# A change to a kernel

A Trainium2 kernel in Tile for eight cores. Each change is traced through the code before it is run; then its result is given, and at the end why.

## The inputs

From the reference program:

~~~python
D_MODEL = 2048
BATCH = 1
SEQ = 512
DEPTH = 1
GRID_W = 64
R_HEADS = 16
R_HEAD_DIM = 64
R_WIDTH = R_HEADS * R_HEAD_DIM
DECAY_LORA = 64
ICLR_LORA = 64
A_Q_HEADS = 16
A_KV_HEADS = 4
A_HEAD_DIM = 64
A_GROUP = A_Q_HEADS // A_KV_HEADS
A_WIDTH = A_Q_HEADS * A_HEAD_DIM
A_KV_WIDTH = A_KV_HEADS * A_HEAD_DIM
AXIS_DIM = A_HEAD_DIM // 2
Q_BLOCK = 128
ROPE_THETA = 10000.0
N_BRANCHES = 2
NORM_EPS = 1e-6
GN_EPS = 64e-5
SHIFT_SIZES = (R_WIDTH, R_WIDTH, R_WIDTH, 2 * DECAY_LORA, 2 * ICLR_LORA)
SHIFT_WIDTH = 3 * R_WIDTH + 2 * DECAY_LORA + 2 * ICLR_LORA
REST_SIZES = (R_WIDTH, A_WIDTH, A_KV_WIDTH, A_KV_WIDTH, A_WIDTH, N_BRANCHES * D_MODEL)
D_IN = SHIFT_WIDTH + 2 * R_WIDTH // 2 * 1 + 2 * A_WIDTH + 2 * A_KV_WIDTH + N_BRANCHES * D_MODEL - R_WIDTH + R_WIDTH // 1 * 0
kernel_name = "hybrid_rwkv7_axial_gqa_gated_block"
_first_inputs = setup_float32
_narrow_inputs = setup_float32
~~~

The reference program's inputs, by name, type and shape, before any split over the cores:

~~~text
x: bfloat16 [1, 512, 2048]
norm_g: bfloat16 [1, 2048]
w_in: bfloat16 [1, 2048, 11008]
shift_mu: bfloat16 [1, 2, 3328]
w0: bfloat16 [1, 2, 1024]
w_up: bfloat16 [1, 2, 64, 1024]
a0: bfloat16 [1, 2, 1024]
a_up: bfloat16 [1, 2, 64, 1024]
k_k: bfloat16 [1, 1024]
k_a: bfloat16 [1, 1024]
r_k: bfloat16 [1, 1024]
gn_w: bfloat16 [1, 1024]
gn_b: bfloat16 [1, 1024]
q_norm_g: bfloat16 [1, 64]
k_norm_g: bfloat16 [1, 64]
w_branch_rwkv: bfloat16 [1, 1024, 2048]
w_branch_attn: bfloat16 [1, 1024, 2048]
w_out: bfloat16 [1, 2048, 2048]
final_norm_g: bfloat16 [2048]
~~~

## The kernel

This version passes the check below. Parts that the changes do not touch are left out, as marked.

~~~python
from contextlib import ExitStack, nullcontext
import numpy as np
import ml_dtypes
import concourse.bass as bass
import concourse.tile as tile
from concourse import mybir
from concourse.libnrt import PhysicalAddress
from concourse.masks import make_identity
from concourse.kernels.custom_comms.operand import get_peer_info
from concourse.replica_groups import logical_to_physical_core_id
BF = mybir.dt.bfloat16
F32 = mybir.dt.float32
U16 = mybir.dt.uint16
ACT = mybir.ActivationFunctionType
ALU = mybir.AluOpType
AX = mybir.AxisListType
ALL = ("core_a", "core_b", "hbm")
GROUPS = [list(range(8))]
T, D, KT = 512, 2048, 16
NC4 = 12
KDEC = float(np.exp(-0.5))
def input_shard_spec():
# ... lines 23 to 36 left out
    }
def _constants():
    p = np.arange(128)
    ident = np.eye(128)
    blockones = (p[:, None] // 64 == p[None, :] // 64).astype(np.float64)
    center = ident - blockones / 64.0
    perm = np.zeros((128, 128))
# ... lines 44 to 47 left out
    dup = low * (p[:, None] == p[None, :] % 64)
    dperm = np.concatenate([perm[:, 0:64], perm[:, 0:64]], axis=1) * low
    ones64 = low * np.ones((128, 128))
# ... lines 51 to 54 left out
        before = (q[:, None] < f[None, :]) if d == 0 else (q[:, None] > f[None, :])
        upto = before | (q[:, None] == f[None, :])
        after = (q[:, None] > f[None, :]) if d == 0 else (q[:, None] < f[None, :])
# ... lines 58 to 68 left out
def kernel(tc, ins, outs):
    nc = tc.nc
    V, A, G, PE, SP = nc.vector, nc.scalar, nc.gpsimd, nc.tensor, nc.sync
# ... lines 72 to 78 left out
    with stack:
        sb = stack.enter_context(tc.sbuf_pool(name="sb", bufs=1))
# ... lines 81 to 83 left out
        ptp = stack.enter_context(tc.psum_pool(name="ptp", bufs=1))
        def S(shape, name, dt=BF, tag=None, bufs=None):
            if tag is None:
                return sb.tile(shape, dt, name=name)
            return sb.tile(shape, dt, name=name, tag=tag, bufs=bufs)
        def aux(shape, dt=F32):
            return axp.tile(shape, dt, name="aux", tag="aux")
        def mmt():
            return mmp.tile([128, T], F32, name="mm", tag="mm")
        def att(shape, dt=F32):
            return atp.tile(shape, dt, name="att", tag="att")
# ... lines 95 to 102 left out
        ET = mybir.EngineType
        phase1 = ExitStack()
        phase1.enter_context(tc.manual_schedule(engines={ET.SP, ET.PE, ET.Activation, ET.DVE}))
        def after(bi, other):
            tc.add_manual_dep(bi.ins, getattr(other, "ins", other).name, mybir.DependencyInfo(
                mybir.DependencyClass.Sync, mybir.DependencyReason.DATA), reason="dma order")
# ... lines 109 to 111 left out
        gate = [None]
        def loadw(name, parts, eng=SP):
            n = sum(c for _, c in parts)
            t = S([128, KT, n], name, tag="c4", bufs=NC4)
            o = 0
            for col, c in parts:
                bi = eng.dma_start(out=t[:, :, o:o + c],
                                   in_=w_in[0, :, bass.ds(col, c)].rearrange("(k p) c -> p k c", p=128))
                if gate[0] is not None:
                    after(bi, gate[0])
                o += c
            return t
        def load2(name, rows, nk=KT, eng=SP):
            ts = []
            for i in range(nk // 8):
                t = S([128, 8, 256], f"{name}{i}", tag="c4", bufs=NC4)
                bi = eng.dma_start(out=t[:], in_=rows[i * 1024:(i + 1) * 1024].rearrange("(k p) c -> p k c", p=128))
                if gate[0] is not None:
                    after(bi, gate[0])
                ts.append(t)
            return ts
# ... lines 133 to 136 left out
        A.dma_start(out=xw[64:65, :], in_=x[0, bass.ds((pid * 64 + (T - 1)) % T, 1), :])
        A.dma_start(out=xw[65:66, :], in_=x[0, bass.ds((pid * 64 + 64) % T, 1), :])
# ... lines 139 to 145 left out
        G.dma_start(out=prow2[0:2, :], in_=ins["w0"][0])
        G.dma_start(out=prow2[2:4, :], in_=ins["a0"][0])
        for i, nm in enumerate(["k_k", "k_a", "r_k", "gn_w", "gn_b"]):
            G.dma_start(out=prow2[4 + i:5 + i, :], in_=ins[nm][0:1, :])
        for j, nm in enumerate(["q_norm_g", "k_norm_g"]):
            G.dma_start(out=prow2[9 + j:10 + j, :].rearrange("o (e c) -> o e c", e=2),
                        in_=ins[nm][0:1, :].unsqueeze(1).to_broadcast([1, 2, 64]))
        G.dma_start(out=upw[:, 0, :], in_=ins["w_up"][0].rearrange("d r c -> (d r) c"))
        G.dma_start(out=upw[:, 1, :], in_=ins["a_up"][0].rearrange("d r c -> (d r) c"))
        epsx = S([128, 1], "epsx", F32)
# ... lines 156 to 187 left out
        NQ = 4
        hq = [S([128, 8, KT // NQ, 64], f"hq{i}") for i in range(NQ)]
# ... lines 190 to 192 left out
        PAT = "R p f -> S p R f"
        cc1 = phase1.enter_context(tc.collective(replica_groups=GROUPS, shared_outs=[t[:] for t in hq + [lall, oa_all] + or_all], sems=NQ + 4))
        for q in range(NQ):
            kq = KT // NQ
            cc1.remote_dma_broadcast_einops(hq[q][:].rearrange("p r k t -> p r (k t)"),
                                            hown[:, q * kq:(q + 1) * kq, :].rearrange("p k t -> p (k t)"),
                                            remote_sem=cc1.sems[q], repeat=PAT)
            cc1.wait_inc(cc1.sems[q], 16, acquire=[hq[q][:]])
        gate[0] = cc1.last_trigger
        w_r = loadw("w_r", [(pid * 128, 128)])
        def proj(ps, w, r0=0, nr=8, c0_=0, cn=128, run=1):
            for k in range(KT):
                wk = w[k // 8][:, k % 8, c0_:c0_ + cn] if isinstance(w, list) else w[:, k, c0_:c0_ + cn]
                with tc.high_priority() if k % run else nullcontext():
                    PE.matmul(ps.rearrange("p (r t) -> p r t", t=64), wk, hq[k // kq][:, r0:r0 + nr, k % kq, :],
                              start=(k == 0), stop=(k == KT - 1))
# ... lines 209 to 217 left out
        par = S([128, 21], "par", F32)
        pp = att([128, 10], BF)
        PE.transpose(pp[:], prow[:], ident0[0:10, 0:10])
        V.tensor_copy(par[:, 0:10], pp[:])
        def pc(i):
            return par[:, i:i + 1]
        c0 = S([128, 5], "c0", F32)
# ... lines 225 to 242 left out
        ident, blockones, center, perm = (cb[:, i * 128:(i + 1) * 128] for i in range(4))
        dup, dperm, ones64 = (cb[:, i * 128:(i + 1) * 128] for i in range(4, 7))
        m0 = 7 * 128
        maskT = [cb[:, m0 + 192 * d: m0 + 192 * d + 128] for d in range(2)]
        maskN = [cb[:, m0 + 192 * d + 128: m0 + 192 * d + 192] for d in range(2)]
# ... lines 248 to 255 left out
        rb, kb, vb = shb
        v3 = lambda t: t[:].rearrange("p (n t) -> p n t", t=64)
        def shift(j, ps):
            A.activation(sh[j][:], ps[:], ACT.Copy, scale=c0[:, j:j + 1])
            V.scalar_tensor_tensor(sh[j][:, 1:T], ps[:, 0:T - 1], pc(j), sh[j][:, 1:T], ALU.mult, ALU.add)
            V.scalar_tensor_tensor(shb[j][:, 0:T - 1], ps[:, 1:T], pc(3 + j), sh[j][:, 0:T - 1], ALU.mult, ALU.add)
            V.tensor_copy(shb[j][:, T - 1:T], sh[j][:, T - 1:T])
        lws, thas, cums, E1, e2s, ar, bt, kt_, keff = [], [], [], [], [], [], [], [], []
# ... lines 264 to 272 left out
        qg8 = S([128, 1], "qg8", F32)
# ... lines 274 to 288 left out
        w_q = loadw("w_q", [(pid * 128 + 4352, 128)])
        kvh = pid // 2
        w_kv = loadw("w_kv", [(kvh * 64 + 5376, 64), (kvh * 64 + 5632, 64)])
        cs = S([128, 2 * T], "cs", F32, tag="PTc", bufs=1)
        after(SP.dma_start(out=cs[:], in_=cs_d[:, :]), gate[0])
        cosT, sinT = cs[:, 0:T], cs[:, T:2 * T]
# ... lines 295 to 305 left out
        inv = [S([128, T], f"inv{i}", F32, tag="f2", bufs=8) for i in range(3)]
# ... lines 307 to 353 left out
        w_zr = loadw("w_zr", [(pid * 128 + 3328, 128)])
        w_za = loadw("w_za", [(pid * 128 + 5888, 128)])
        w_ga = load2("w_ga", w_in[0, :, bass.ds(pid * 256 + 8960, 256)])
        w_gr = load2("w_gr", w_in[0, :, bass.ds(pid * 256 + 6912, 256)])
# ... lines 358 to 361 left out
        after(SP.dma_start(out=xo[:], in_=x[0, :, bass.ds(pid * 256, 256)].rearrange("(i p) c -> p i c", p=128)), gate[0])
        gf = S([128, 256], "gf")
        after(SP.dma_start(out=gf[:], in_=ins["final_norm_g"][:].unsqueeze(0).to_broadcast([128, 256])), gate[0])
        vt = S([128, 4, 128], "vt")
        RW = [S([128, 2, 2, 4, 2, 64], f"RW{d}", tag="rw4", bufs=4) for d in range(2)]
        RH = [t[:, 0] for t in RW]
        WUs = [t[:, 1] for t in RW]
        btt = [S([128, 4, 128], f"btt{d}") for d in range(2)]
        ktt = [S([128, 4, 128], f"ktt{d}") for d in range(2)]
        def tr4(srcs):
            p_ = aux([128, 4, 128], BF)
            for b in range(4):
                PE.transpose(p_[:, b, :], srcs(b), ident)
            return p_
        O_loc = S([128, 8, 64], "oloc", F32)
        Rp = [S([128, 8, 64], f"Rp{d}") for d in range(2)]
        PTm = [S([128, 8, 64], f"PTm{d}") for d in range(2)]
        Qh = [S([128, 8, 64], f"Qh{d}", F32) for d in range(2)]
        units = [(h, b, cp) for b in range(4) for cp in range(2) for h in range(2)]
        dunits = [(h, b, cp) for h in range(2) for b in range(4) for cp in range(2)]
        AM, KM, NM, XT = [], [], [], []
        for d in range(2):
            ar_d, bt_d, kt_d = ar[d], bt[d], kt_[d]
            AK = S([128, 2, 2, 4, 2, 64], f"AK{d}", tag="rw4", bufs=4)
            AM_d, KM_d = AK[:, 0], AK[:, 1]
            N_d = S([128, 2, 4, 64], f"N{d}", tag=f"P{d}", bufs=2)
            hs = lambda h: slice(64 * h, 64 * h + 64)
# ... lines 389 to 395 left out
            pAB = [aux([128, 4, 64]) for _ in range(2)]
            for h, b, cp in units:
                n = 2 * b + cp
                PE.matmul(pAB[h][hs(cp), b, :], ar_d[hs(h), 0, n, :], bt_d[hs(h), n * 64:n * 64 + 64], start=True, stop=True)
            for h in range(2):
                V.tensor_tensor(N_d[:, h], pAB[h][:], maskN[d].unsqueeze(1).to_broadcast([128, 4, 64]), ALU.mult)
            pKA = [aux([128, 4, 2, 64]) for _ in range(2)]
# ... lines 403 to 410 left out
            p_ = tr4(lambda b: ar_d[:, 0, 2 * b:2 * b + 2, :].rearrange("p n t -> p (n t)"))
            A.copy(RH[d][:, :, :, 0, :].rearrange("p h b k -> p b h k"), p_[:].rearrange("p b (h k) -> p b h k", h=2))
            p_ = tr4(lambda b: bt_d[:, b * 128:(b + 1) * 128])
            A.copy(btt[d][:], p_[:])
            p_ = tr4(lambda b: kt_d[:, b * 128:(b + 1) * 128])
            A.copy(ktt[d][:], p_[:])
# ... lines 417 to 419 left out
        p_ = tr4(lambda b: vb[:, b * 128:(b + 1) * 128])
        A.copy(vt[:], p_[:])
        hs = lambda h: slice(64 * h, 64 * h + 64)
        cur = []
        for d in range(2):
# ... lines 425 to 427 left out
            cur.append((NM[d][:], AM[d][:, :, :, 0, :], X0))
        for j in range(5):
            for d in range(2):
                Pc, PTc, Xc = cur[d]
                pP = aux([128, 2, 4, 64])
                for h, b, cp in dunits:
                    PE.matmul(pP[hs(cp), h, b, :], PTc[hs(cp), h, b, :], Pc[hs(cp), h, b, :], start=True, stop=True)
                Pn = S([128, 2, 4, 64], f"P{d}_{j}", tag=f"P{d}", bufs=2)
                A.copy(Pn[:], pP[:])
                PTn = None
                if j < 4:
                    pPT = aux([128, 2, 4, 64])
                    for h, b, cp in dunits:
                        PE.matmul(pPT[hs(cp), h, b, :], Pc[hs(cp), h, b, :], PTc[hs(cp), h, b, :], start=True, stop=True)
                    PTn_t = S([128, 2, 4, 64], f"PT{d}_{j}", tag=f"PT{d}", bufs=2)
                    (A.copy if d == 0 else V.tensor_copy)(PTn_t[:], pPT[:])
                    PTn = PTn_t[:]
                pX = aux([128, 2, 4, 64])
                for h, b, cp in dunits:
                    PE.matmul(pX[hs(cp), h, b, :], Pn[hs(cp), h, b, :], Xc[hs(cp), h, b, :], start=True, stop=True)
                Xn = S([128, 2, 4, 64], f"X{d}_{j + 1}", tag=f"X{d}", bufs=2)
                V.tensor_tensor(Xn[:], pX[:], Xc[:], ALU.add)
                cur[d] = (Pn[:], PTn, Xn)
# ... lines 451 to 455 left out
        Sst = [S([128, 8, 64], f"Sst{d}") for d in range(2)]
# ... lines 457 to 467 left out
        pair = lambda t: t.rearrange("p (b c) t -> p b c t", c=2)
        Dcs = []
        for d in range(2):
            WU = WUs[d]
# ... lines 472 to 482 left out
        orders = [list(range(8)), list(range(7, -1, -1))]
        Ol_v = pair(O_loc[:])
        for d in range(2):
            WU = WUs[d]
# ... lines 487 to 502 left out
            last_s = V.tensor_copy(Sst[d][:, orders[d][1], :], Qh[d][:, orders[d][0], :])
        for i in range(1, 7):
            pS = aux([128, 2, 64])
            with tc.issue_after(last_s.ins):
                for d in range(2):
                    n = orders[d][i]
                    for h in range(2):
                        PE.matmul(pS[hs(h), d, :], PTm[d][hs(h), n, :], Sst[d][hs(h), n, :], start=True, stop=True)
            for d in range(2):
                n, nx = orders[d][i], orders[d][i + 1]
                dcol = 64 if d == 0 else 0
                last_s = V.scalar_tensor_tensor(Sst[d][:, nx, :], pS[:, d, :], E1[d][:, n, dcol:dcol + 1], Qh[d][:, n, :], ALU.mult, ALU.add)
        kes = S([128, T], "kes", tag="b1", bufs=8)
        G.tensor_tensor(kes[:], keff[0][:], keff[1][:], ALU.add)
        G.tensor_tensor(kes[:], kes[:], rb[:], ALU.mult)
        rkb = S([128, 128], "rkb")
        G.tensor_scalar(rkb[:], blockones, pc(16), None, ALU.mult)
        pcf = aux([128, T])
        PE.matmul(pcf[:], rkb[:], kes[:], start=True, stop=True)
        cvb = S([128, T], "cvb", F32)
        V.tensor_tensor(cvb[:], pcf[:], vb[:], ALU.mult)
        V.tensor_scalar(cvb[:], cvb[:], pc(18), None, ALU.add)
        ps_q = mmt()
        proj(ps_q[:], w_q, run=8)
        qg = S([128, T], "qg", tag="b1", bufs=8)
        qsq = S([128, T], "qsq", tag="b1", bufs=8)
        A.activation(qsq[:], ps_q[:], ACT.Square)
        A.activation(qg[:], ps_q[:], ACT.Copy, scale=qg8[:])
        ps_kv = mmt()
        proj(ps_kv[:], w_kv, run=8)
        kg = S([128, T], "kg", tag="b1", bufs=8)
        ksq = S([128, T], "ksq", tag="b1", bufs=8)
        va = S([128, T], "va")
        A.activation(ksq[:], ps_kv[:], ACT.Square)
        A.activation(kg[:], ps_kv[:], ACT.Copy, scale=par[:, 20:21])
        V.tensor_copy(va[:], ps_kv[:])
        for i, (lhs, sq) in ((1, (blockones, qsq)), (2, (ones64, ksq))):
            p_ = att([128, T])
            PE.matmul(p_[:], lhs, sq[:], start=True, stop=True)
            A.activation(inv[i][:], p_[:], ACT.Ln, scale=1.0 / 64, bias=epsx[:])
            A.activation(inv[i][:], inv[i][:], ACT.Exp, scale=-0.5)
        rot = []
        for i, (lhs1, lhs2, src, nm) in enumerate(((None, perm, qg, "q"), (dup, dperm, kg, "k"))):
            t1 = S([128, T], f"rt1{nm}", F32, tag="f2", bufs=8)
            t2 = S([128, T], f"rt2{nm}", F32, tag="f2", bufs=8)
            ro = S([128, T], f"ro{nm}", tag=None if nm == "q" else "b1", bufs=8)
            if lhs1 is None:
                G.tensor_tensor(t1[:], src[:], cosT, ALU.mult)
            else:
                p1 = att([128, T])
                PE.matmul(p1[:], lhs1, src[:], start=True, stop=True)
                V.tensor_tensor(t1[:], p1[:], cosT, ALU.mult)
            p2 = att([128, T])
            PE.matmul(p2[:], lhs2, src[:], start=True, stop=True)
            V.tensor_tensor(t2[:], p2[:], sinT, ALU.mult)
            G.tensor_tensor(t1[:], t1[:], t2[:], ALU.add)
            G.tensor_tensor(ro[:], t1[:], inv[1 + i][:], ALU.mult)
            rot.append(ro)
        qr, kr = rot
        kz = []
        for e in range(2):
            z_ = S([128, T], f"kz{e}")
            V.tensor_scalar(z_[:], kr[:], blockones[:, 64 * e:64 * e + 1], None, ALU.mult)
            kz.append(z_)
        vat = S([128, 4, 64], "vat")
        pv = att([128, 4, 128], BF)
        for c in range(4):
            PE.transpose(pv[:, c, :], va[:, c * 128:(c + 1) * 128], ident)
        V.tensor_copy(vat[:], pv[:, :, 64:128])
        PT = S([128, 2, 4, T], "PT", tag="PTc", bufs=1)
        def score(i):
            qt, e = i // 2, i % 2
            psc = att([128, T])
            PE.matmul(psc[:], qr[:, qt * 128:(qt + 1) * 128], kz[e][:], start=True, stop=True)
            return psc
        psc_next = score(0)
        for i in range(8):
            qt, e = i // 2, i % 2
            psc = psc_next
            nm = sb.tile([128, 1], F32, name=f"nm{i}")
            V.tensor_reduce(nm[:], psc[:], AX.X, ALU.max, negate=True)
            pe_ = S([128, T], f"pe{i}", tag="pe", bufs=3)
            sm = sb.tile([128, 1], F32, name=f"sm{i}")
            A.activation(pe_[:], psc[:], ACT.Exp, bias=nm[:], accum_out=sm[:])
            if i < 7:
                psc_next = score(i + 1)
            V.reciprocal(sm[:], sm[:])
            V.tensor_scalar(pe_[:], pe_[:], sm[:], None, ALU.mult)
            if e == 0:
                p_ = ptp.tile([128, 2, 4, 128], BF, name="pt", tag="pt")
            for c in range(4):
                PE.transpose(p_[:, e, c, :], pe_[:, c * 128:(c + 1) * 128], ident)
            (A.copy if e else V.tensor_copy)(PT[:, e, :, qt * 128:(qt + 1) * 128], p_[:, e])
        silu = []
        for nm, w in (("r", w_zr), ("a", w_za)):
            ps = mmt()
            proj(ps[:], w, run=4)
            th = S([128, T], "th" + nm, tag="b1", bufs=8)
            z = S([128, T], "z" + nm, tag="b1", bufs=8)
            s_ = S([128, T], "s" + nm)
            last_th = A.activation(th[:], ps[:], ACT.Tanh, scale=0.5)
            V.tensor_scalar(z[:], ps[:], 0.5, None, ALU.mult)
            V.scalar_tensor_tensor(s_[:], th[:], 1.0, z[:], ALU.add, ALU.mult)
            silu.append(s_)
        szr, sza = silu
        after(A.preload_act_table_set("natural_log_exp_and_others"), last_th)
# ... lines 609 to 616 left out
        po = att([128, T])
# ... lines 618 to 620 left out
        oa = S([128, T], "oa", tag="b1", bufs=8)
        V.tensor_tensor(oa[:], po[:], sza[:], ALU.mult)
# ... lines 623 to 626 left out
        xsq = S([128, T], "xsq", tag="b1", bufs=8)
        A.activation(xsq[:], pcn[:], ACT.Square)
        pvr = aux([128, T])
        pvr_mm = PE.matmul(pvr[:], blockones, xsq[:], start=True, stop=True)
        grs = S([128, T], "grs", F32, tag="f2", bufs=8)
        A.activation(grs[:], pvr[:], ACT.Ln, scale=1.0 / 64, bias=epsgn[:])
        gn_exp = A.activation(grs[:], grs[:], ACT.Exp, scale=-0.5)
        gnv = S([128, T], "gnv", F32, tag="f2", bufs=8)
        V.tensor_tensor(gnv[:], pcn[:], grs[:], ALU.mult)
        V.scalar_tensor_tensor(gnv[:], gnv[:], pc(17), cvb[:], ALU.mult, ALU.add)
        orr = S([128, T], "orr", tag="b1", bufs=8)
        V.tensor_tensor(orr[:], gnv[:], szr[:], ALU.mult)
# ... lines 639 to 641 left out
        W2 = 258
# ... lines 643 to 646 left out
        cc2 = stack.enter_context(tc.collective(replica_groups=GROUPS, shared_outs=[t[:] for t in mg_all + yall], sems=8))
        def gather2(i, dst, src):
            cc2.remote_dma_broadcast_einops(dst, src, remote_sem=cc2.sems[i], repeat=PAT)
            cc2.wait_inc(cc2.sems[i], 16, acquire=[dst])
        def to_root(i, dst, src):
            with tc.high_priority():
                for arm in tc.SwitchCoreId([mybir.EngineType.Pool], n=128):
                    rank = arm.logical % 8
                    chip = [PhysicalAddress.from_phys(logical_to_physical_core_id(arm.logical - rank + r, arm.node_id_4)) for r in range(8)]
                    peers = [get_peer_info(c, chip[0]) for c in chip]
                    me = peers[rank]
                    cc2.remote_dma(dst[:, rank, :], src, remote_sem=cc2.sems[i], pid=me.peer_pid, routing_id=me.peer_routing_id, dma_engine_mask=me.peer_dma_mask)
                    if rank == 0:
                        cc2.wait_inc(cc2.sems[i], sum(bin(p.peer_dma_mask).count("1") for p in peers), acquire=[dst])
        def gates(hf):
            out_ = []
            for nm, w in (("a", w_ga), ("r", w_gr)):
                ps = mmt()
                for m in range(2):
                    proj(ps[:, m * 256:(m + 1) * 256], w, 4 * hf, 4, c0_=m * 128, run=4)
                g_ = S([128, 2, 256], f"g{nm}{hf}")
                A.copy(g_[:], ps[:].rearrange("p (m t) -> p m t", m=2))
                with tc.issue_after(gn_exp.ins):
                    last = A.activation(g_[:], g_[:], ACT.Tanh, scale=0.5)
                V.tensor_scalar(g_[:], g_[:], 0.5, 0.5, ALU.mult, ALU.add)
                out_.append(g_)
            return out_, last
        def attn_branch(hf, ga):
            pa_ = att([128, T])
            for m in range(2):
                for k in range(8):
                    PE.matmul(pa_[:, m * 256:(m + 1) * 256], wb_a[:, k, m * 128:(m + 1) * 128], oa_all[:, k, hf * 256:(hf + 1) * 256],
                              start=(k == 0), stop=(k == 7))
            ma = S([128, 2, 256], f"ma{hf}")
            V.tensor_tensor(ma[:], pa_[:].rearrange("p (m t) -> p m t", m=2), ga[:], ALU.mult)
            return ma
        def rwkv_branch(hf, ma, gr):
            for i in range(2):
                pr_ = aux([128, 2, 128])
                for m in range(2):
                    for k in range(8):
                        PE.matmul(pr_[:, m, :], wb_r[:, k, m * 128:(m + 1) * 128],
                                  or_all[hf][:, k, i * 128:(i + 1) * 128], start=(k == 0), stop=(k == 7))
                mr = S([128, 2, 128], f"mr{hf}{i}", tag="mr", bufs=2)
                mg = S([128, 2, 128], f"mg{hf}{i}")
                t_ = slice(i * 128, (i + 1) * 128)
                V.tensor_tensor(mr[:], pr_[:], gr[:, :, t_], ALU.mult)
                V.tensor_tensor(mg[:], mr[:], ma[:, :, t_], ALU.add)
                gather2(2 * hf + i, mg_all[2 * hf + i][:], mg[:].rearrange("p m t -> p (m t)"))
        def outp(i):
            py = aux([128, 256])
            for k in range(KT):
                PE.matmul(py[:], mg_all[i][:, k // 2, (k % 2) * 128:(k % 2) * 128 + 128], w_o[k // 8][:, k % 8, :], start=(k == 0), stop=(k == KT - 1))
            y = S([128, 256], f"y{i}", F32, tag="f2", bufs=8)
            ys = S([128, 256], f"ys{i}", F32, tag="f2", bufs=8)
            msg = S([128, W2], f"msg{i}", U16)
            V.tensor_tensor(y[:], py[:], xo[:, i, :], ALU.add)
            A.activation(ys[:], y[:], ACT.Square, accum_out=msg[:, 256:258].bitcast(F32))
            V.tensor_tensor(msg[:, 0:256].bitcast(BF), y[:], gf[:], ALU.mult)
            to_root(4 + i, yall[i][:], msg[:])
        (ga0, gr0), _ = gates(0)
        (ga1, gr1), last_th = gates(1)
        after(A.preload_act_table_set("natural_log_exp_and_others"), last_th)
        mas = [attn_branch(0, ga0), attn_branch(1, ga1)]
        rwkv_branch(0, mas[0], gr0)
        rwkv_branch(1, mas[1], gr1)
        def fin(i):
            tok = slice(i * 128, (i + 1) * 128)
            st = S([128, 1], f"st{i}", F32)
            V.tensor_reduce(st[:], yall[i][:, :, 256:258].bitcast(F32), AX.XY, ALU.add)
            A.activation(st[:], st[:], ACT.Ln, scale=1.0 / D, bias=epsx[:])
            A.activation(st[:], st[:], ACT.Exp, scale=-0.5)
            fo = S([128, 8, 256], f"fo{i}", tag="c4", bufs=NC4)
            V.tensor_scalar(fo[:], yall[i][:, :, 0:256].bitcast(BF), st[:], None, ALU.mult)
            SP.dma_start(out=out[0, tok, :].rearrange("p (r c) -> p r c", r=8), in_=fo[:])
        with tc.manual_schedule(engines={ET.DVE, ET.Activation, ET.SP, ET.Pool}):
# ... lines 723 to 731 left out
~~~

## The check

Each version is built for the chip and then run in the instruction-level simulator with its race detector on. The run must end, and the outputs must be finite and agree with the reference within bounds. A version can fail by a data race, a semaphore race, a deadlock, NaN or inf, wrong values, a read of memory that it has not written, or a refusal by the build. The simulator fills memory that was never written with NaN and refuses most reads of bytes that still belong to an earlier tile. Tile gives a tile its slot at its first write; tiles of one tag take their slots in the order in which the code first writes them, while other ready work may be reordered; a deadlock over slots is found when the kernel is built. The race detector takes semaphore waits and drains, with what follows from them, as order. Queue order serves between TensorE's matmuls and transposes, except in the row-tile case below; on another engine it does not order a compute instruction's write after an earlier compute instruction's read, whatever the distance. It also counts as data races, when nothing orders them, two engines on one PSUM bank and 32-partition quadrant, reads included; two matmuls from different row tiles of one tiling mode into one bank and quadrant; and two Pool instructions in which different Q7 cores both read or both write the same 16 partitions, the cores being counted from each operand's start partition. A wait on an engine's compute instruction covers its earlier compute instructions. Most reads of SBUF or PSUM bytes last written under another tensor's name are refused, padding included.

## Change 1, to the kernel above

~~~diff
--- before.py
+++ after.py
@@ -373,19 +373,71 @@
             for b in range(4):
                 PE.transpose(p_[:, b, :], srcs(b), ident)
             return p_
+        phase2 = ExitStack()
+        phase2.enter_context(tc.manual_schedule(engines={ET.PE}))
         O_loc = S([128, 8, 64], "oloc", F32)
         Rp = [S([128, 8, 64], f"Rp{d}") for d in range(2)]
         PTm = [S([128, 8, 64], f"PTm{d}") for d in range(2)]
         Qh = [S([128, 8, 64], f"Qh{d}", F32) for d in range(2)]
         units = [(h, b, cp) for b in range(4) for cp in range(2) for h in range(2)]
         dunits = [(h, b, cp) for h in range(2) for b in range(4) for cp in range(2)]
-        AM, KM, NM, XT = [], [], [], []
-        for d in range(2):
+        hs = lambda h: slice(64 * h, 64 * h + 64)
+        va = S([128, T], "va")
+        qg = S([128, T], "qg", tag="b1", bufs=8)
+        qsq = S([128, T], "qsq", tag="b1", bufs=8)
+        kg = S([128, T], "kg", tag="b1", bufs=8)
+        ksq = S([128, T], "ksq", tag="b1", bufs=8)
+        silu, gsb, late = {}, {}, []
+        norm_exp = []
+        def proj_steps(ps, w, r0=0, nr=8, c0_=0, cn=128):
+            for k in range(KT):
+                wk = w[k // 8][:, k % 8, c0_:c0_ + cn] if isinstance(w, list) else w[:, k, c0_:c0_ + cn]
+                PE.matmul(ps.rearrange("p (r t) -> p r t", t=64), wk, hq[k // kq][:, r0:r0 + nr, k % kq, :],
+                          start=(k == 0), stop=(k == KT - 1))
+                yield nr / 8
+        def filler_steps():
+            ps = mmt()
+            yield from proj_steps(ps[:], w_kv)
+            A.activation(ksq[:], ps[:], ACT.Square)
+            A.activation(kg[:], ps[:], ACT.Copy, scale=par[:, 20:21])
+            V.tensor_copy(va[:], ps[:])
+            ps = mmt()
+            yield from proj_steps(ps[:], w_q)
+            A.activation(qsq[:], ps[:], ACT.Square)
+            A.activation(qg[:], ps[:], ACT.Copy, scale=qg8[:])
+            for nm, w in (("a", w_za), ("r", w_zr)):
+                ps = mmt()
+                yield from proj_steps(ps[:], w)
+                th = S([128, T], "th" + nm, tag="b1", bufs=8)
+                z = S([128, T], "z" + nm, tag="b1", bufs=8)
+                s_ = S([128, T], "s" + nm)
+                with tc.issue_after(norm_exp[-1].ins):
+                    last_th = A.activation(th[:], ps[:], ACT.Tanh, scale=0.5)
+                V.tensor_scalar(z[:], ps[:], 0.5, None, ALU.mult)
+                V.scalar_tensor_tensor(s_[:], th[:], 1.0, z[:], ALU.add, ALU.mult)
+                silu[nm] = s_
+            after(A.preload_act_table_set("natural_log_exp_and_others"), last_th)
+            for hf in range(2):
+                for nm, w in (("a", w_ga), ("r", w_gr)):
+                    ps = mmt()
+                    for m in range(2):
+                        yield from proj_steps(ps[:, m * 256:(m + 1) * 256], w, 4 * hf, 4, c0_=m * 128)
+                    g_ = S([128, 2, 256], f"g{nm}{hf}")
+                    A.copy(g_[:], ps[:].rearrange("p (m t) -> p m t", m=2))
+                    gsb[nm, hf] = g_
+        filler = filler_steps()
+        def fill(n):
+            while n > 1e-6:
+                c = next(filler, None)
+                if c is None:
+                    return
+                n -= c
+        AM, KM, NM = [], [], []
+        def chunk_mats(d):
             ar_d, bt_d, kt_d = ar[d], bt[d], kt_[d]
             AK = S([128, 2, 2, 4, 2, 64], f"AK{d}", tag="rw4", bufs=4)
             AM_d, KM_d = AK[:, 0], AK[:, 1]
             N_d = S([128, 2, 4, 64], f"N{d}", tag=f"P{d}", bufs=2)
-            hs = lambda h: slice(64 * h, 64 * h + 64)
             pBA = [aux([128, 4, 2, 64]) for _ in range(2)]
             for h, b, cp in units:
                 n = 2 * b + cp
@@ -393,13 +445,13 @@
             for h in range(2):
                 V.tensor_tensor(AM_d[:, h].rearrange("p b s t -> p b (s t)"), pBA[h][:].rearrange("p b s t -> p b (s t)"),
                                 maskT[d].unsqueeze(1).to_broadcast([128, 4, 128]), ALU.mult)
-            pAB = [aux([128, 4, 64]) for _ in range(2)]
+            pAB = aux([128, 2, 4, 64])
             for h, b, cp in units:
                 n = 2 * b + cp
-                PE.matmul(pAB[h][hs(cp), b, :], ar_d[hs(h), 0, n, :], bt_d[hs(h), n * 64:n * 64 + 64], start=True, stop=True)
-            for h in range(2):
-                V.tensor_tensor(N_d[:, h], pAB[h][:], maskN[d].unsqueeze(1).to_broadcast([128, 4, 64]), ALU.mult)
-            pKA = [aux([128, 4, 2, 64]) for _ in range(2)]
+                PE.matmul(pAB[hs(cp), h, b, :], ar_d[hs(h), 0, n, :], bt_d[hs(h), n * 64:n * 64 + 64], start=True, stop=True)
+            V.tensor_tensor(N_d[:].rearrange("p h b t -> p (h b) t"), pAB[:].rearrange("p h b t -> p (h b) t"),
+                            maskN[d].unsqueeze(1).to_broadcast([128, 8, 64]), ALU.mult)
+            pKA = [att([128, 4, 2, 64]) for _ in range(2)]
             for h, b, cp in units:
                 n = 2 * b + cp
                 PE.matmul(pKA[h][hs(cp), b, :, :], kt_d[hs(h), n * 64:n * 64 + 64], ar_d[hs(h), :, n, :], start=True, stop=True)
@@ -408,51 +460,154 @@
                 kv_ = KM_d[:, h].rearrange("p b s t -> p b (s t)")
                 G.tensor_tensor(kv_, kv_, maskT[d].unsqueeze(1).to_broadcast([128, 4, 128]), ALU.mult)
             AM.append(AM_d); KM.append(KM_d); NM.append(N_d)
-            p_ = tr4(lambda b: ar_d[:, 0, 2 * b:2 * b + 2, :].rearrange("p n t -> p (n t)"))
-            A.copy(RH[d][:, :, :, 0, :].rearrange("p h b k -> p b h k"), p_[:].rearrange("p b (h k) -> p b h k", h=2))
-            p_ = tr4(lambda b: bt_d[:, b * 128:(b + 1) * 128])
-            A.copy(btt[d][:], p_[:])
-            p_ = tr4(lambda b: kt_d[:, b * 128:(b + 1) * 128])
-            A.copy(ktt[d][:], p_[:])
+        def token_major(d):
+            ar_d, bt_d, kt_d = ar[d], bt[d], kt_[d]
+            p1 = tr4(lambda b: ar_d[:, 0, 2 * b:2 * b + 2, :].rearrange("p n t -> p (n t)"))
+            p2 = tr4(lambda b: bt_d[:, b * 128:(b + 1) * 128])
+            p3 = tr4(lambda b: kt_d[:, b * 128:(b + 1) * 128])
+            V.tensor_copy(RH[d][:, :, :, 0, :].rearrange("p h b k -> p b h k"), p1[:].rearrange("p b (h k) -> p b h k", h=2))
+            A.copy(btt[d][:], p2[:])
+            V.tensor_copy(ktt[d][:], p3[:])
         ps_v = mmt()
         proj(ps_v[:], w_v)
         shift(2, ps_v)
+        chunk_mats(0)
+        fill(8)
+        token_major(0)
+        chunk_mats(1)
+        fill(8)
+        token_major(1)
         p_ = tr4(lambda b: vb[:, b * 128:(b + 1) * 128])
         A.copy(vt[:], p_[:])
-        hs = lambda h: slice(64 * h, 64 * h + 64)
+        fill(4)
         cur = []
         for d in range(2):
             X0 = S([128, 2, 4, 64], f"X{d}_0", tag=f"X{d}", bufs=2)
             V.tensor_tensor(X0[:].rearrange("p h b t -> p (h b) t"), AM[d][:, :, :, 0, :].rearrange("p h b t -> p (h b) t"),
                             eye.unsqueeze(1).to_broadcast([128, 8, 64]), ALU.add)
-            cur.append((NM[d][:], AM[d][:, :, :, 0, :], X0))
-        for j in range(5):
+            cur.append([NM[d][:], AM[d][:, :, :, 0, :], X0])
+        def neu_x(d, j):
+            Pn, _, Xc = cur[d]
+            pX = aux([128, 2, 4, 64])
+            for h, b, cp in dunits:
+                PE.matmul(pX[hs(cp), h, b, :], Pn[hs(cp), h, b, :], Xc[hs(cp), h, b, :], start=True, stop=True)
+            Xn = S([128, 2, 4, 64], f"X{d}_{j + 1}", tag=f"X{d}", bufs=2)
+            V.tensor_tensor(Xn[:], pX[:], Xc[:], ALU.add)
+            cur[d][2] = Xn
+        def neu_p(d, j):
+            Pc, PTc, _ = cur[d]
+            pP = aux([128, 2, 4, 64])
+            for h, b, cp in dunits:
+                PE.matmul(pP[hs(cp), h, b, :], PTc[hs(cp), h, b, :], Pc[hs(cp), h, b, :], start=True, stop=True)
+            Pn = S([128, 2, 4, 64], f"P{d}_{j}", tag=f"P{d}", bufs=2)
+            A.copy(Pn[:], pP[:])
+            PTn = None
+            if j < 4:
+                pPT = aux([128, 2, 4, 64])
+                for h, b, cp in dunits:
+                    PE.matmul(pPT[hs(cp), h, b, :], Pc[hs(cp), h, b, :], PTc[hs(cp), h, b, :], start=True, stop=True)
+                PTn_t = S([128, 2, 4, 64], f"PT{d}_{j}", tag=f"PT{d}", bufs=2)
+                (A.copy if d == 0 else V.tensor_copy)(PTn_t[:], pPT[:])
+                PTn = PTn_t[:]
+            cur[d][0], cur[d][1] = Pn[:], PTn
+        def norm(i, lhs, sq):
+            p_ = att([128, T])
+            PE.matmul(p_[:], lhs, sq[:], start=True, stop=True)
+            A.activation(inv[i][:], p_[:], ACT.Ln, scale=1.0 / 64, bias=epsx[:])
+            norm_exp.append(A.activation(inv[i][:], inv[i][:], ACT.Exp, scale=-0.5))
+        rot = {}
+        def rope(i, lhs1, lhs2, src, nm):
+            t1 = S([128, T], f"rt1{nm}", F32, tag="f2", bufs=8)
+            t2 = S([128, T], f"rt2{nm}", F32, tag="f2", bufs=8)
+            ro = S([128, T], f"ro{nm}", tag=None if nm == "q" else "b1", bufs=8)
+            if lhs1 is None:
+                G.tensor_tensor(t1[:], src[:], cosT, ALU.mult)
+            else:
+                p1 = att([128, T])
+                PE.matmul(p1[:], lhs1, src[:], start=True, stop=True)
+                V.tensor_tensor(t1[:], p1[:], cosT, ALU.mult)
+            p2 = att([128, T])
+            PE.matmul(p2[:], lhs2, src[:], start=True, stop=True)
+            V.tensor_tensor(t2[:], p2[:], sinT, ALU.mult)
+            G.tensor_tensor(t1[:], t1[:], t2[:], ALU.add)
+            G.tensor_tensor(ro[:], t1[:], inv[i][:], ALU.mult)
+            rot[nm] = ro
+        vat = S([128, 4, 64], "vat")
+        kz = []
+        def att_prep(step):
+            if step == 0:
+                norm(2, ones64, ksq)
+            elif step == 1:
+                rope(2, dup, dperm, kg, "k")
+                for e in range(2):
+                    z_ = S([128, T], f"kz{e}")
+                    V.tensor_scalar(z_[:], rot["k"][:], blockones[:, 64 * e:64 * e + 1], None, ALU.mult)
+                    kz.append(z_)
+            elif step == 2:
+                norm(1, blockones, qsq)
+            elif step == 3:
+                rope(1, None, perm, qg, "q")
+            elif step == 4:
+                pv = ptp.tile([128, 4, 128], BF, name="pt", tag="pt")
+                for c in range(4):
+                    PE.transpose(pv[:, c, :], va[:, c * 128:(c + 1) * 128], ident)
+                V.tensor_copy(vat[:], pv[:, :, 64:128])
+        PT = S([128, 2, 4, T], "PT", tag="PTc", bufs=1)
+        pes, ptt = {}, [None]
+        def score(i):
+            if i > 7:
+                return
+            qt, e = i // 2, i % 2
+            psc = att([128, T])
+            PE.matmul(psc[:], rot["q"][:, qt * 128:(qt + 1) * 128], kz[e][:], start=True, stop=True)
+            nm = sb.tile([128, 1], F32, name=f"nm{i}")
+            V.tensor_reduce(nm[:], psc[:], AX.X, ALU.max, negate=True)
+            pe_ = S([128, T], f"pe{i}", tag="pe", bufs=3)
+            sm = sb.tile([128, 1], F32, name=f"sm{i}")
+            A.activation(pe_[:], psc[:], ACT.Exp, bias=nm[:], accum_out=sm[:])
+            V.reciprocal(sm[:], sm[:])
+            V.tensor_scalar(pe_[:], pe_[:], sm[:], None, ALU.mult)
+            pes[i] = pe_
+        def trans(i):
+            qt, e = i // 2, i % 2
+            if e == 0:
+                ptt[0] = ptp.tile([128, 2, 4, 128], BF, name="pt", tag="pt")
+            p_ = ptt[0]
+            for c in range(4):
+                PE.transpose(p_[:, e, c, :], pes[i][:, c * 128:(c + 1) * 128], ident)
+            (A.copy if e else V.tensor_copy)(PT[:, e, :, qt * 128:(qt + 1) * 128], p_[:, e])
+        slots = [lambda: att_prep(0), lambda: att_prep(2), lambda: att_prep(1), lambda: att_prep(3), lambda: att_prep(4),
+                 lambda: (score(0), score(1))]
+        slots += [lambda i=i: (trans(i), score(i + 2)) for i in range(8)]
+        slots = iter(slots)
+        def slot(n):
+            a_ = next(slots, None)
+            if a_ is not None:
+                a_()
+            fill(n)
+        kes = S([128, T], "kes", tag="b1", bufs=8)
+        rkb = S([128, 128], "rkb")
+        cvb = S([128, T], "cvb", F32)
+        def bonus():
+            G.tensor_tensor(kes[:], keff[0][:], keff[1][:], ALU.add)
+            G.tensor_tensor(kes[:], kes[:], rb[:], ALU.mult)
+            G.tensor_scalar(rkb[:], blockones, pc(16), None, ALU.mult)
+        bonus()
+        for j in range(6):
             for d in range(2):
-                Pc, PTc, Xc = cur[d]
-                pP = aux([128, 2, 4, 64])
-                for h, b, cp in dunits:
-                    PE.matmul(pP[hs(cp), h, b, :], PTc[hs(cp), h, b, :], Pc[hs(cp), h, b, :], start=True, stop=True)
-                Pn = S([128, 2, 4, 64], f"P{d}_{j}", tag=f"P{d}", bufs=2)
-                A.copy(Pn[:], pP[:])
-                PTn = None
-                if j < 4:
-                    pPT = aux([128, 2, 4, 64])
-                    for h, b, cp in dunits:
-                        PE.matmul(pPT[hs(cp), h, b, :], Pc[hs(cp), h, b, :], PTc[hs(cp), h, b, :], start=True, stop=True)
-                    PTn_t = S([128, 2, 4, 64], f"PT{d}_{j}", tag=f"PT{d}", bufs=2)
-                    (A.copy if d == 0 else V.tensor_copy)(PTn_t[:], pPT[:])
-                    PTn = PTn_t[:]
-                pX = aux([128, 2, 4, 64])
-                for h, b, cp in dunits:
-                    PE.matmul(pX[hs(cp), h, b, :], Pn[hs(cp), h, b, :], Xc[hs(cp), h, b, :], start=True, stop=True)
-                Xn = S([128, 2, 4, 64], f"X{d}_{j + 1}", tag=f"X{d}", bufs=2)
-                V.tensor_tensor(Xn[:], pX[:], Xc[:], ALU.add)
-                cur[d] = (Pn[:], PTn, Xn)
+                if j > 0:
+                    neu_x(d, j - 1)
+                if j < 5:
+                    neu_p(d, j)
+                if j == 5 and d == 1:
+                    break
+                slot(3)
         for d in range(2):
             pZ = aux([128, 2, 4, 64])
             for h, b, cp in dunits:
                 PE.matmul(pZ[hs(cp), h, b, :], KM[d][hs(cp), h, b, 0, :], vt[hs(cp), b, hs(h)], start=True, stop=True)
             A.copy(RH[d][:, :, :, 1, :], pZ[:])
+        slot(4)
         Sst = [S([128, 8, 64], f"Sst{d}") for d in range(2)]
         for d in range(2):
             XTd, WU = cur[d][2], WUs[d]
@@ -465,6 +620,8 @@
                     A.copy(WU[:, h], pW[:])
                 else:
                     V.tensor_copy(WU[:, h], pW[:])
+            if d == 1:
+                slot(4)
         pair = lambda t: t.rearrange("p (b c) t -> p b c t", c=2)
         Dcs = []
         for d in range(2):
@@ -480,6 +637,9 @@
             for cp in range(2):
                 V.tensor_tensor(pair(PTm[d][:])[:, :, cp, :], eye.unsqueeze(1).to_broadcast([128, 4, 64]), pRP[cp][:, 1], ALU.subtract)
                 V.tensor_tensor(pair(Rp[d][:])[:, :, cp, :], pair(ar[d][:, 1])[:, :, cp, :], pRP[cp][:, 0], ALU.subtract)
+            if d == 0:
+                slot(4)
+        slot(4)
         orders = [list(range(8)), list(range(7, -1, -1))]
         Ol_v = pair(O_loc[:])
         for d in range(2):
@@ -500,112 +660,23 @@
                     A.copy(Ol_v[:, :, cp, :], pQO[cp][:, 1])
                 else:
                     V.tensor_tensor(Ol_v[:, :, cp, :], pQO[cp][:, 1], Ol_v[:, :, cp, :], ALU.add)
-            last_s = V.tensor_copy(Sst[d][:, orders[d][1], :], Qh[d][:, orders[d][0], :])
+            V.tensor_copy(Sst[d][:, orders[d][1], :], Qh[d][:, orders[d][0], :])
+            slot(4)
+        pcf = aux([128, T])
+        PE.matmul(pcf[:], rkb[:], kes[:], start=True, stop=True)
+        V.tensor_tensor(cvb[:], pcf[:], vb[:], ALU.mult)
+        V.tensor_scalar(cvb[:], cvb[:], pc(18), None, ALU.add)
         for i in range(1, 7):
             pS = aux([128, 2, 64])
-            with tc.issue_after(last_s.ins):
-                for d in range(2):
-                    n = orders[d][i]
-                    for h in range(2):
-                        PE.matmul(pS[hs(h), d, :], PTm[d][hs(h), n, :], Sst[d][hs(h), n, :], start=True, stop=True)
+            for d in range(2):
+                n = orders[d][i]
+                for h in range(2):
+                    PE.matmul(pS[hs(h), d, :], PTm[d][hs(h), n, :], Sst[d][hs(h), n, :], start=True, stop=True)
             for d in range(2):
                 n, nx = orders[d][i], orders[d][i + 1]
                 dcol = 64 if d == 0 else 0
-                last_s = V.scalar_tensor_tensor(Sst[d][:, nx, :], pS[:, d, :], E1[d][:, n, dcol:dcol + 1], Qh[d][:, n, :], ALU.mult, ALU.add)
-        kes = S([128, T], "kes", tag="b1", bufs=8)
-        G.tensor_tensor(kes[:], keff[0][:], keff[1][:], ALU.add)
-        G.tensor_tensor(kes[:], kes[:], rb[:], ALU.mult)
-        rkb = S([128, 128], "rkb")
-        G.tensor_scalar(rkb[:], blockones, pc(16), None, ALU.mult)
-        pcf = aux([128, T])
-        PE.matmul(pcf[:], rkb[:], kes[:], start=True, stop=True)
-        cvb = S([128, T], "cvb", F32)
-        V.tensor_tensor(cvb[:], pcf[:], vb[:], ALU.mult)
-        V.tensor_scalar(cvb[:], cvb[:], pc(18), None, ALU.add)
-        ps_q = mmt()
-        proj(ps_q[:], w_q, run=8)
-        qg = S([128, T], "qg", tag="b1", bufs=8)
-        qsq = S([128, T], "qsq", tag="b1", bufs=8)
-        A.activation(qsq[:], ps_q[:], ACT.Square)
-        A.activation(qg[:], ps_q[:], ACT.Copy, scale=qg8[:])
-        ps_kv = mmt()
-        proj(ps_kv[:], w_kv, run=8)
-        kg = S([128, T], "kg", tag="b1", bufs=8)
-        ksq = S([128, T], "ksq", tag="b1", bufs=8)
-        va = S([128, T], "va")
-        A.activation(ksq[:], ps_kv[:], ACT.Square)
-        A.activation(kg[:], ps_kv[:], ACT.Copy, scale=par[:, 20:21])
-        V.tensor_copy(va[:], ps_kv[:])
-        for i, (lhs, sq) in ((1, (blockones, qsq)), (2, (ones64, ksq))):
-            p_ = att([128, T])
-            PE.matmul(p_[:], lhs, sq[:], start=True, stop=True)
-            A.activation(inv[i][:], p_[:], ACT.Ln, scale=1.0 / 64, bias=epsx[:])
-            A.activation(inv[i][:], inv[i][:], ACT.Exp, scale=-0.5)
-        rot = []
-        for i, (lhs1, lhs2, src, nm) in enumerate(((None, perm, qg, "q"), (dup, dperm, kg, "k"))):
-            t1 = S([128, T], f"rt1{nm}", F32, tag="f2", bufs=8)
-            t2 = S([128, T], f"rt2{nm}", F32, tag="f2", bufs=8)
-            ro = S([128, T], f"ro{nm}", tag=None if nm == "q" else "b1", bufs=8)
-            if lhs1 is None:
-                G.tensor_tensor(t1[:], src[:], cosT, ALU.mult)
-            else:
-                p1 = att([128, T])
-                PE.matmul(p1[:], lhs1, src[:], start=True, stop=True)
-                V.tensor_tensor(t1[:], p1[:], cosT, ALU.mult)
-            p2 = att([128, T])
-            PE.matmul(p2[:], lhs2, src[:], start=True, stop=True)
-            V.tensor_tensor(t2[:], p2[:], sinT, ALU.mult)
-            G.tensor_tensor(t1[:], t1[:], t2[:], ALU.add)
-            G.tensor_tensor(ro[:], t1[:], inv[1 + i][:], ALU.mult)
-            rot.append(ro)
-        qr, kr = rot
-        kz = []
-        for e in range(2):
-            z_ = S([128, T], f"kz{e}")
-            V.tensor_scalar(z_[:], kr[:], blockones[:, 64 * e:64 * e + 1], None, ALU.mult)
-            kz.append(z_)
-        vat = S([128, 4, 64], "vat")
-        pv = att([128, 4, 128], BF)
-        for c in range(4):
-            PE.transpose(pv[:, c, :], va[:, c * 128:(c + 1) * 128], ident)
-        V.tensor_copy(vat[:], pv[:, :, 64:128])
-        PT = S([128, 2, 4, T], "PT", tag="PTc", bufs=1)
-        def score(i):
-            qt, e = i // 2, i % 2
-            psc = att([128, T])
-            PE.matmul(psc[:], qr[:, qt * 128:(qt + 1) * 128], kz[e][:], start=True, stop=True)
-            return psc
-        psc_next = score(0)
-        for i in range(8):
-            qt, e = i // 2, i % 2
-            psc = psc_next
-            nm = sb.tile([128, 1], F32, name=f"nm{i}")
-            V.tensor_reduce(nm[:], psc[:], AX.X, ALU.max, negate=True)
-            pe_ = S([128, T], f"pe{i}", tag="pe", bufs=3)
-            sm = sb.tile([128, 1], F32, name=f"sm{i}")
-            A.activation(pe_[:], psc[:], ACT.Exp, bias=nm[:], accum_out=sm[:])
-            if i < 7:
-                psc_next = score(i + 1)
-            V.reciprocal(sm[:], sm[:])
-            V.tensor_scalar(pe_[:], pe_[:], sm[:], None, ALU.mult)
-            if e == 0:
-                p_ = ptp.tile([128, 2, 4, 128], BF, name="pt", tag="pt")
-            for c in range(4):
-                PE.transpose(p_[:, e, c, :], pe_[:, c * 128:(c + 1) * 128], ident)
-            (A.copy if e else V.tensor_copy)(PT[:, e, :, qt * 128:(qt + 1) * 128], p_[:, e])
-        silu = []
-        for nm, w in (("r", w_zr), ("a", w_za)):
-            ps = mmt()
-            proj(ps[:], w, run=4)
-            th = S([128, T], "th" + nm, tag="b1", bufs=8)
-            z = S([128, T], "z" + nm, tag="b1", bufs=8)
-            s_ = S([128, T], "s" + nm)
-            last_th = A.activation(th[:], ps[:], ACT.Tanh, scale=0.5)
-            V.tensor_scalar(z[:], ps[:], 0.5, None, ALU.mult)
-            V.scalar_tensor_tensor(s_[:], th[:], 1.0, z[:], ALU.add, ALU.mult)
-            silu.append(s_)
-        szr, sza = silu
-        after(A.preload_act_table_set("natural_log_exp_and_others"), last_th)
+                V.scalar_tensor_tensor(Sst[d][:, nx, :], pS[:, d, :], E1[d][:, n, dcol:dcol + 1], Qh[d][:, n, :], ALU.mult, ALU.add)
+            slot(4)
         pO = aux([128, 8, 64])
         for n in range(8):
             for h in range(2):
@@ -614,20 +685,27 @@
                     PE.matmul(pO[hs(h), n, :], Sst[d][hs(h), n, :], Rp[d][hs(h), n, :], start=(i == 0), stop=(i == len(ds_) - 1))
         wkv = S([128, T], "wkv", tag="b1", bufs=8)
         V.tensor_tensor(wkv[:], pO[:].rearrange("p n t -> p (n t)"), O_loc[:].rearrange("p n t -> p (n t)"), ALU.add)
+        for a_ in slots:
+            a_()
+            fill(4)
+        fill(4)
+        while "r" not in silu:
+            fill(1)
         po = att([128, T])
         for c in range(4):
             for e in range(2):
                 PE.matmul(po[hs(e), :], vat[:, c, :], PT[:, e, c, :], start=(c == 0), stop=(c == 3))
         oa = S([128, T], "oa", tag="b1", bufs=8)
-        V.tensor_tensor(oa[:], po[:], sza[:], ALU.mult)
+        V.tensor_tensor(oa[:], po[:], silu["a"][:], ALU.mult)
         cc1.remote_dma_broadcast_einops(oa_all[:], oa[:], remote_sem=cc1.sems[NQ + 1], repeat=PAT)
         cc1.wait_inc(cc1.sems[NQ + 1], 16, acquire=[oa_all[:]])
         pcn = aux([128, T])
         PE.matmul(pcn[:], center, wkv[:], start=True, stop=True)
         xsq = S([128, T], "xsq", tag="b1", bufs=8)
         A.activation(xsq[:], pcn[:], ACT.Square)
+        fill(5)
         pvr = aux([128, T])
-        pvr_mm = PE.matmul(pvr[:], blockones, xsq[:], start=True, stop=True)
+        PE.matmul(pvr[:], blockones, xsq[:], start=True, stop=True)
         grs = S([128, T], "grs", F32, tag="f2", bufs=8)
         A.activation(grs[:], pvr[:], ACT.Ln, scale=1.0 / 64, bias=epsgn[:])
         gn_exp = A.activation(grs[:], grs[:], ACT.Exp, scale=-0.5)
@@ -635,10 +713,17 @@
         V.tensor_tensor(gnv[:], pcn[:], grs[:], ALU.mult)
         V.scalar_tensor_tensor(gnv[:], gnv[:], pc(17), cvb[:], ALU.mult, ALU.add)
         orr = S([128, T], "orr", tag="b1", bufs=8)
-        V.tensor_tensor(orr[:], gnv[:], szr[:], ALU.mult)
+        V.tensor_tensor(orr[:], gnv[:], silu["r"][:], ALU.mult)
         for i in range(2):
             cc1.remote_dma_broadcast_einops(or_all[i][:], orr[:, i * 256:(i + 1) * 256], remote_sem=cc1.sems[NQ + 2 + i], repeat=PAT)
             cc1.wait_inc(cc1.sems[NQ + 2 + i], 16, acquire=[or_all[i][:]])
+        fill(1000)
+        for key in (("a", 0), ("r", 0), ("a", 1), ("r", 1)):
+            with tc.issue_after(gn_exp.ins):
+                last_th = A.activation(gsb[key][:], gsb[key][:], ACT.Tanh, scale=0.5)
+            V.tensor_scalar(gsb[key][:], gsb[key][:], 0.5, 0.5, ALU.mult, ALU.add)
+        after(A.preload_act_table_set("natural_log_exp_and_others"), last_th)
+        phase2.close()
         W2 = 258
         mg_all = [S([128, 8, 256], f"mgall{i}", tag="c4", bufs=NC4) for i in range(4)]
         yall = [S([128, 8, W2], f"yall{i}", U16, tag="rw4", bufs=4) for i in range(4)]
@@ -658,19 +743,6 @@
                     cc2.remote_dma(dst[:, rank, :], src, remote_sem=cc2.sems[i], pid=me.peer_pid, routing_id=me.peer_routing_id, dma_engine_mask=me.peer_dma_mask)
                     if rank == 0:
                         cc2.wait_inc(cc2.sems[i], sum(bin(p.peer_dma_mask).count("1") for p in peers), acquire=[dst])
-        def gates(hf):
-            out_ = []
-            for nm, w in (("a", w_ga), ("r", w_gr)):
-                ps = mmt()
-                for m in range(2):
-                    proj(ps[:, m * 256:(m + 1) * 256], w, 4 * hf, 4, c0_=m * 128, run=4)
-                g_ = S([128, 2, 256], f"g{nm}{hf}")
-                A.copy(g_[:], ps[:].rearrange("p (m t) -> p m t", m=2))
-                with tc.issue_after(gn_exp.ins):
-                    last = A.activation(g_[:], g_[:], ACT.Tanh, scale=0.5)
-                V.tensor_scalar(g_[:], g_[:], 0.5, 0.5, ALU.mult, ALU.add)
-                out_.append(g_)
-            return out_, last
         def attn_branch(hf, ga):
             pa_ = att([128, T])
             for m in range(2):
@@ -704,12 +776,9 @@
             A.activation(ys[:], y[:], ACT.Square, accum_out=msg[:, 256:258].bitcast(F32))
             V.tensor_tensor(msg[:, 0:256].bitcast(BF), y[:], gf[:], ALU.mult)
             to_root(4 + i, yall[i][:], msg[:])
-        (ga0, gr0), _ = gates(0)
-        (ga1, gr1), last_th = gates(1)
-        after(A.preload_act_table_set("natural_log_exp_and_others"), last_th)
-        mas = [attn_branch(0, ga0), attn_branch(1, ga1)]
-        rwkv_branch(0, mas[0], gr0)
-        rwkv_branch(1, mas[1], gr1)
+        mas = [attn_branch(0, gsb["a", 0]), attn_branch(1, gsb["a", 1])]
+        rwkv_branch(0, mas[0], gsb["r", 0])
+        rwkv_branch(1, mas[1], gsb["r", 1])
         def fin(i):
             tok = slice(i * 128, (i + 1) * 128)
             st = S([128, 1], f"st{i}", F32)
~~~

### Trace

1. The hunks, in order.
 - Hunk 1 (373 on): opens `phase2` with a manual order for PE. It moves `va`, `qg`, `qsq`, `kg`, `ksq` (four on tag `b1`) ahead of their writers, and adds `proj_steps`, the generator `filler_steps` and `fill`. The chunk loop becomes `chunk_mats(d)`.
 - Hunk 2: `pAB` changes from two `aux` tiles, one per h, to one `[128, 2, 4, 64]` tile. `pKA` moves from `aux` to `att`.
 - Hunk 3: adds `token_major`, the Neumann steps `neu_x`/`neu_p`, `norm`, `rope`, `att_prep`, `score`, `trans`, the `slots` list and `slot(n)`, and runs the loop with `slot(3)`.
 - Hunks 4 to 7: `slot(4)` calls between the state stages. The old straight-line q, kv, attention and silu blocks go, and `pcf` moves before the scan.
 - Hunks 8 and 9: drain the slots, take silu by name, `fill(1000)`, the gate tanh, `phase2.close()`.
 - The remaining hunks: `gates` is removed, and the branches read `gsb`.

2. Sizes. `pAB` holds 2·4·64 = 512 fp32 per partition, 2048 bytes, exactly one bank. `pv` in `ptp` holds 512 bf16, and the other `pt` tile 1024 bf16 = 2048 bytes, one bank. The pool depths of `aux`, `att` and `mm` stand in lines left out (81 to 83).

3. Operands of the merged mask multiply. `N_d[:]` flattens to `[128, 8, 64]`, `pAB` likewise, and `maskN[d]` broadcasts to `[128, 8, 64]`. One input is in PSUM and one in SBUF, with a bf16 output to SBUF. The shape closes.

4. Matmuls into `pAB`: `PE.matmul(pAB[hs(cp), h, b, :], ar_d[hs(h), 0, n, :], bt_d[hs(h), n * 64:n * 64 + 64], ...)`. The contraction partitions are `hs(h)`, so h = 0 uses array rows 0-63 and h = 1 rows 64-127. The output partitions are `hs(cp)`.
 - `units` runs b, then cp, then h innermost. First trips: (h0,b0,cp0), (h1,b0,cp0), (h0,b0,cp1), (h1,b0,cp1). Middle: (h0,b2,cp0), (h1,b2,cp0). Last: (h0,b3,cp1), (h1,b3,cp1).
 - Trips 1 and 2 write partitions 0-63 of the same bank, quadrants 0 and 1, from different row tiles of the 64-row mode, at columns 0 and 256.
 - Does anything order them? Both are on TensorE with no semaphore between them, only queue order. The Trainium skill's PSUM page says two TensorE writes from different row tiles into one bank × quadrant collide. Disjoint columns do not help, since the rule goes by bank and quadrant.
 - The replaced `pAB[h]` kept one tile, so one bank, per h. This is a real conflict.

5. Do other matmuls share that fault? In `neu_p` and `neu_x` the operands and the output all sit at `hs(cp)`, so each quadrant sees one row tile. `pKA[h]` still has one tile per h. `pS` uses `hs(h)` throughout, and `po` contracts over all 128 rows. Those close. The fault is confined to `pAB`, for both d.

6. The filler count. `proj_steps` yields `nr / 8` = 1.0 per k when nr = 8, so `fill(n)` advances n matmuls.
 - Steps 1 to 16 are `w_kv`. `ksq`, `kg` and `va` are written when `next` is called for the 17th time.
 - Steps 17 to 32 are `w_q`. `A.activation(qsq[:], ps[:], ACT.Square)` and the write of `qg` are traced at the 33rd call.
 - Before the Neumann loop: `fill(8)`, `fill(8)`, `fill(4)` = 20 calls. `ksq` and `kg` are written by then; `qsq` and `qg` are not.

7. The slots by hand. `slot(n)` runs `a_()` first and then `fill(n)`.
 - j=0, d=0: `att_prep(0)`, which is `norm(2, ones64, ksq)`. Its writer came at call 17, and 20 calls have been made. This read closes. Calls become 23.
 - j=0, d=1: `att_prep(2)`, which is `norm(1, blockones, qsq)`. It traces `PE.matmul(p_[:], lhs, sq[:], ...)` on `qsq` after 23 calls. The writer needs call 33. Is there another writer of `qsq`? The removed block held the only other one. So the read is traced before any write of the tile.
 - j=1, d=0: `att_prep(1)`, rope of k, reads `kg` and `inv[2]`, both written. Calls go from 26 to 29.
 - j=1, d=1: `att_prep(3)`, rope of q. It reads `qg` in `G.tensor_tensor(t1[:], src[:], cosT, ALU.mult)` and in the `perm` matmul at 29 calls, again before call 33.
 - j=2, d=0: `att_prep(4)` transposes `va`, written at call 17. Calls go from 32 to 35, so only now are `qsq` and `qg` written.

8. Could scheduling repair step 7? Dependencies come from the traced access history, so the norm matmul has no producer and the later Square becomes a write after that read. PE is in manual order as well, and the norm matmul stands ahead of the last ten `w_q` matmuls. Nothing can bring the Square forward. The read takes bytes of a `b1` tile that no instruction has written under that name: NaN fill, or an earlier `b1` tile's data.

9. `norm_exp[-1]` in the filler is first used at call 49, and `att_prep(0)` has appended by then. It is not an empty list.

10. Slot rings. `pe` has 3 bufs: scores 0 and 1 are open, then trans(i) comes before score(i+2), so at most three are live. `PT` shares `PTc` with `cs`, and its first write in `trans(0)` is traced after the rope reads of `cs`. `pt` has one buffer: `pv` is copied out to `vat` before `trans(0)` needs it. These close. `aux` and `att` depths are not visible, so `token_major`'s three tiles cannot be counted; the copies that release them are on V and A, which this phase does not order by hand.

11. The drain. `while "r" not in silu` ends, because `w_zr`'s post code runs at call 65. `fill(1000)` exhausts the gates before `gsb` is read. These close.

12. Weighing. Two faults stand on every schedule. The row-tile conflict on `pAB` comes earlier in the instruction stream, as a report of the race detector. The read of `qsq` with no writer is already fixed in the trace: the tile has no slot from a first write when the norm matmul needs its address, so it can stop the build itself, or stop the simulator at the read. Because the unwritten read can be met as early as the build, it ranks first and the bank conflict second. The forecast is a failure by reading `qsq` before anything writes it.

Verdict before the run: it reads memory that it has not written, or goes out of bounds (chance of passing: 3 in 100).

### Result

The version failed with a data race.

~~~text
concourse.bass_interp.WorkerRaceCondition: Worker process crashed during simulation: 1 (exit code 1), 2 (exit code 1), 3 (exit code 1), 4 (exit code 1), 5 (exit code 1), 6 (exit code 1), 7 (exit code 1), 8 (exit code 1)
Worker 1 raised bass_rust.PsumBankConflict: PSUM bank conflict (core 0): PE WRITE(aux_560) and the earlier PE WRITE(aux_560) both use PSUM bank 4, partitions 0-31, and nothing orders them: the earlier instruction is PE instruction #328 and engine PE is only synchronized with PE instructions through #262. PSUM collision: two Tensor Engine matmuls from different row tiles (stationary operands at SBUF partitions 0 and 64, tiling mode 64x64) write the same PSUM bank quadrant (partitions 0-63 and 0-63) without ordering. The PE array runs different row tiles of one tiling mode concurrently; on trn2  [cut]
Prior Instruction I-561 :  PE Matmult out=[dt.float32@aux_560_set:[[512, 64], [1, 64]]] in=[dt.bfloat16@bt0_444_set:[[512, 64], [1, 64]], dt.bfloat16@ar0_441_set:[[1024, 64], [1, 64]]] start_tensor_calc=True stop_tensor_calc=True tile_size=(64, 64) tile_position=(0, 0) ldweights=False  layer=timed_kernel
Current Instruction I-562 :  PE Matmult out=[dt.float32@aux_560_set+256:[[512, 64], [1, 64]]] in=[dt.bfloat16@bt0_444_set+32768:[[512, 64], [1, 64]], dt.bfloat16@ar0_441_set+65536:[[1024, 64], [1, 64]]] start_tensor_calc=True stop_tensor_calc=True tile_size=(64, 64) tile_position=(64, 0) ldweights=False  layer=timed_kernel
Prior Instruction Traceback:
File "kernel.py", line 474, in kernel
chunk_mats(0)
File "kernel.py", line 451, in chunk_mats
PE.matmul(pAB[hs(cp), h, b, :], ar_d[hs(h), 0, n, :], bt_d[hs(h), n * 64:n * 64 + 64], start=True, stop=True)
~~~

## Trying a fix

Step 4 found the bank conflict: `aux_560` is the merged `pAB`; I-561 (h = 0, `tile_position=(0, 0)`) and I-562 (h = 1, `(64, 0)`, column 256) share bank 4, partitions 0-63. Step 7 found the next fault, `qsq` read before call 33.

~~~diff
--- before.py
+++ after.py
@@ -446,10 +446,10 @@
                 V.tensor_tensor(AM_d[:, h].rearrange("p b s t -> p b (s t)"), pBA[h][:].rearrange("p b s t -> p b (s t)"),
                                 maskT[d].unsqueeze(1).to_broadcast([128, 4, 128]), ALU.mult)
-            pAB = aux([128, 2, 4, 64])
+            pAB = [aux([128, 4, 64]) for _ in range(2)]
             for h, b, cp in units:
                 n = 2 * b + cp
-                PE.matmul(pAB[hs(cp), h, b, :], ar_d[hs(h), 0, n, :], bt_d[hs(h), n * 64:n * 64 + 64], start=True, stop=True)
-            V.tensor_tensor(N_d[:].rearrange("p h b t -> p (h b) t"), pAB[:].rearrange("p h b t -> p (h b) t"),
-                            maskN[d].unsqueeze(1).to_broadcast([128, 8, 64]), ALU.mult)
+                PE.matmul(pAB[h][hs(cp), b, :], ar_d[hs(h), 0, n, :], bt_d[hs(h), n * 64:n * 64 + 64], start=True, stop=True)
+            for h in range(2):
+                V.tensor_tensor(N_d[:, h], pAB[h][:], maskN[d].unsqueeze(1).to_broadcast([128, 4, 64]), ALU.mult)
             pKA = [att([128, 4, 2, 64]) for _ in range(2)]
             for h, b, cp in units:
@@ -594,4 +594,5 @@
             G.tensor_scalar(rkb[:], blockones, pc(16), None, ALU.mult)
         bonus()
+        fill(13)
         for j in range(6):
             for d in range(2):
~~~

Each h gets its own bank again, so interleaved row tiles no longer share a bank. The 20 earlier filler calls plus 13 make 33, so `qsq` and `qg` are written before any slot reads them. `kes` still takes its `b1` slot before `qsq`. The risk is slot pressure: `aux`, `mm` and `b1` holders in left-out lines under the manual PE order, or a further fault in the slots that the first one hid. Chance of passing: 66 in 100.

The patched version passed the check.

The run confirms that the two edits together pass; it was not run on a chip. Separate banks for the two values of h cure the collision. `fill(13)` was not tested alone, but by the count it puts the writes of `qsq` and `qg` ahead of their reads. Given up is the merged `pAB` with its single multiply. Thirteen filler matmuls that would have stood between the Neumann steps now stand ahead of them, and the slots draw later filler matmuls instead.

## Why change 1 failed

The rule that decides is stated by the check, and the Trainium skill's PSUM page agrees: TensorE writes from different row tiles of one tiling mode into one bank and quadrant collide, disjoint columns or not, and queue order does not separate them.

Before the change, `pAB = [aux([128, 4, 64]) for _ in range(2)]` protected these lines: two live PSUM tiles never share a bank.

A chip would be harmed: that page measured error 1004 at four or more fp32 columns per matmul, and these write 64 (not run).

The trace in hindsight. Step 4 reached the reported pair exactly. Step 12 went wrong: "the unwritten read can be met as early as the build" was assumed, with no printed rule that the build refuses such a read. The message shows that the build gave a program. Issue order then settles the rank: `chunk_mats(0)` comes before the first `fill(8)`, while the `qsq` read comes in the second `slot(3)` of the Neumann loop.

Step 7's counts stand: `att_prep(2)` is traced after 23 calls, and the writes of `qsq` and `qg` need call 33. What that read would report was not run, since the patched version removes it together with the bank conflict: `fill(13)` brings the calls to 33 before the first slot.

Step 8 miscounts: after 23 matmuls, 16 of them `w_kv`, nine `w_q` matmuls remain, not ten. Step 1 misnumbers the later hunks: the slots are drained in hunk 7, `fill(1000)` and `phase2.close()` stand in hunk 8, and `gates` is removed in hunk 9.

To carry over. When PSUM tiles are merged, list for each bank and quadrant the operands' start partitions of its matmuls; different row tiles of one tiling mode, with only queue order between them, collide there even at disjoint columns. When two faults on one engine are certain, rank them by that engine's instruction order unless a stated rule makes the build refuse one.
